# A change to a kernel

A Trainium2 kernel in Tile. Each change is traced through the code before it is run; then its result is given, and at the end why.

## The inputs

From the reference program:

~~~python
D_MODEL = 1024
BATCH = 1
SEQ = 1024
DEPTH = 1
DEC_BATCH = 8
DEC_SEQ = 4
PAST_LEN = 512
PAGE_SIZE = 128
MIX_WIDTH = D_MODEL
ATTN_WIDTH = MIX_WIDTH // 2
SSM_WIDTH = MIX_WIDTH - ATTN_WIDTH
HEAD_DIM = 64
N_HEADS = ATTN_WIDTH // HEAD_DIM
SSM_GROUP = 16
N_GROUPS = SSM_WIDTH // SSM_GROUP
STATE_DIM = 64
D_FF = 4 * D_MODEL
PLE_DIM = 256
Q_BLOCK = 128
IN_WIDTH = 3 * ATTN_WIDTH + N_HEADS + SSM_WIDTH
ALPHA = (2.0 * DEPTH) ** 0.25
BETA = (8.0 * DEPTH) ** -0.25
LN_EPS = 1e-5
FGATE_BIAS = 3.0
DT_MIN = 1e-3
DT_MAX = 1e-1
NEG_INF = -1e30
kernel_name = "fox_s5_parallel_heads_deepnorm_step"
~~~

The reference program's inputs, by name, type and shape:

~~~text
x_prompt: float32 [1, 1024, 1024]
x_sample: float32 [8, 4, 1024]
cache_k: float32 [1, 40, 128, 8, 64]
cache_v: float32 [1, 40, 128, 8, 64]
cache_logf: float32 [1, 40, 128, 8]
state_re: float32 [1, 8, 32, 64]
state_im: float32 [1, 8, 32, 64]
page_table: int32 [8, 4]
p_prompt: float32 [1, 1, 1024, 256]
p_sample: float32 [1, 8, 4, 256]
ln_in_g: float32 [1024]
ln_in_b: float32 [1024]
w_in: float32 [1, 1024, 2056]
b_f: float32 [1, 8]
lam_re: float32 [1, 32, 64]
lam_im: float32 [1, 32, 64]
log_dt: float32 [1, 32]
b_re: float32 [1, 32, 64, 16]
b_im: float32 [1, 32, 64, 16]
c_re: float32 [1, 32, 16, 64]
c_im: float32 [1, 32, 16, 64]
d_skip: float32 [1, 32, 16]
w_glu: float32 [1, 512, 512]
b_glu: float32 [1, 512]
w_out: float32 [1, 1024, 1024]
ln1_g: float32 [1, 1024]
ln1_b: float32 [1, 1024]
w_up: float32 [1, 1024, 4096]
w_down: float32 [1, 4096, 1024]
w_pe: float32 [1, 256, 1024]
w_pg: float32 [1, 1024, 1024]
b_pg: float32 [1, 1024]
ln2_g: float32 [1, 1024]
ln2_b: float32 [1, 1024]
~~~

## The kernel

This version passes the check below. Parts that the changes do not touch are left out, as marked.

~~~python
from contextlib import ExitStack
import numpy as np
import concourse.bass as bass
import concourse.tile as tile
from concourse import mybir
F32 = mybir.dt.float32
F32R = mybir.dt.float32r
I32 = mybir.dt.int32
U32 = mybir.dt.uint32
AF = mybir.ActivationFunctionType
ALU = mybir.AluOpType
AX = mybir.AxisListType
PSUM = bass.MemoryType.PSUM
DRAM = bass.MemoryType.DRAM
D = 1024
T = 1024
NS = 32
NT = T + NS
KD = D // 128
CH = NT // 3
HN = NT // 2
PC = NT // 4
H = 8
HD = 64
AW = 512
# ... lines 26 to 28 left out
NG = 32
GH = 16
FF = 4096
# ... lines 32 to 60 left out
def fox_s5_step(tc, a, o):
    nc = tc.nc
    V, S, G, PE, SY = nc.vector, nc.scalar, nc.gpsimd, nc.tensor, nc.sync
    ctx = ExitStack()
    def pool(name, bufs=1, stack=ctx, side="left", space=None):
# ... lines 66 to 69 left out
    def tt(e, out, x, y, op):
        e.tensor_tensor(out, x, y, op=op)
    def ts(e, out, x, s1, op0, s2=None, op1=None):
# ... lines 73 to 76 left out
    def stt(out, x, s, y, op0, op1):
        V.scalar_tensor_tensor(out=out, in0=x, scalar=s, in1=y, op0=op0, op1=op1)
    def f(x):
        return x.bitcast(F32)
    MUL, ADD, SUB, MAX, MIN = ALU.mult, ALU.add, ALU.subtract, ALU.max, ALU.min
    cp = pool("const")
    dp = pool("dram", space=DRAM)
    wp = pool("wts")
    cur = {}
    def psum(name, **bufs):
        if cur:
            cur["ctx"].close()
        cur["ctx"] = ExitStack()
        cur["pool"] = pool(name, stack=cur["ctx"], space=PSUM)
        cur["bufs"] = bufs
    def bank2(name, tag="w"):
        return cur["pool"].tile([128, 2, 512], F32, tag=tag, name=name, bufs=cur["bufs"][tag])
    def bank(name="x", tag="b"):
        return cur["pool"].tile([128, 512], F32, tag=tag, name=name, bufs=cur["bufs"][tag])
# ... lines 96 to 112 left out
    tiles = [(i * 128, 128) for i in range(8)] + [(T, NS)]
# ... lines 114 to 120 left out
        SY.dma_start(out=t, in_=vec.rearrange("(k p) -> p k", p=128))
# ... lines 122 to 124 left out
        SY.dma_start(out=t, in_=vec.rearrange("(o d) -> o d", o=1).broadcast_to([128, D]))
        return t
    def split(x, hi, lo, e=V):
        S.copy(hi, x)
        tt(e, lo, x, f(hi), SUB)
# ... lines 130 to 133 left out
    def load_w(ap, nk=8):
        raw = wp.tile([128, nk, 128], F32, tag="raw", name="raw", bufs=2)
        SY.dma_start(out=raw, in_=ap.rearrange("(k p) c -> p k c", p=128))
        hi = wp.tile([128, nk, 128], F32R, tag="whi", name="whi", bufs=2)
        lo = wp.tile([128, nk, 128], F32R, tag="wlo", name="wlo", bufs=2)
# ... lines 139 to 149 left out
    def dense(w, x, nk, n=CH, last=CH):
        p2, p1 = bank2("mm2"), bank("mm1")
        mm3([(p2[:, 0, :n], 0, n), (p2[:, 1, :n], n, n), (p1[:, :last], 2 * n, last)], w, x, nk)
        return p2[:, :, :n], p1[:, :last]
    def ln_norm(p, halves, r):
        st = p.tile([128, 2, 6], F32, tag="lnst", name="st", bufs=3)
# ... lines 156 to 158 left out
        V.bn_aggr(out=mv[:r], in_=st[:r])
# ... lines 160 to 169 left out
    with ExitStack() as st0:
        lp = pool("ln0", stack=st0, side="right")
        def load_x(i):
            t0, r = tiles[i]
            xt = lp.tile([128, D], F32, tag="x", name="xt", bufs=4)
# ... lines 175 to 177 left out
        def prep(i):
            xt = xts[i] if i < len(xts) else load_x(i)
# ... lines 180 to 185 left out
        SY.dma_start(out=ident, in_=a["consts"][:, IDENT:IDENT + 128])
        gr = lp.tile([16, 128], F32, name="gr")
# ... lines 188 to 192 left out
        for k in range(0, KD, 2):
            raw = wp.tile([128, 2, AW], F32, tag="raw", name="rawv", bufs=2)
# ... lines 195 to 199 left out
        ps = bank("psg", "f")
# ... lines 201 to 203 left out
        for i, (t0, r) in enumerate(tiles):
# ... lines 205 to 216 left out
            for k in range(0, KD, 4):
                x, hi, lo = (z[:, k:k + 4, :r] if z is hf else z[:, k:k + 4, t0:t0 + r] for z in (hf, hhi, hlo))
# ... lines 219 to 226 left out
            if thin:
                xx = lp.tile([128, KD, 2 * NS], F32R, name="xx")
# ... lines 229 to 249 left out
    SY.dma_start(out=cst[:, TRI:OM], in_=a["consts"][:, TRI:OM])
# ... lines 251 to 259 left out
    with ExitStack() as st1:
# ... lines 261 to 275 left out
        ps = flip()
# ... lines 277 to 281 left out
        SY.dma_start(out=ldt, in_=a["log_dt"].broadcast_to([128, NG]))
# ... lines 283 to 316 left out
        th, mg = small("th"), small("mg")
# ... lines 318 to 322 left out
        S.activation(out=sn, in_=thr, func=AF.Sin)
        S.activation(out=cs, in_=thr, func=AF.Abs)
        S.activation(out=cs, in_=cs, func=AF.Sin, scale=-1.0, bias=hpi)
# ... lines 326 to 370 left out
        p1, p2 = (sc.tile([128, 9, NG], F32, name=n) for n in ("p1", "p2"))
# ... lines 372 to 418 left out
        fr, fh, fl_ = (sc.tile([128, 16], F32, name=n) for n in ("fr", "fh_", "fl_"))
# ... lines 420 to 453 left out
        def operators(m):
# ... lines 455 to 490 left out
            for u in range(2):
                stt(ks[:, u, 0:16], cst[:, I16:I16 + 16], dsk[:, 2 * m + u:2 * m + u + 1], ks[:, u, 0:16], MUL, ADD)
# ... lines 493 to 501 left out
        def chunks(w):
            for c in range(3):
                ps = bank("mmc", ptag[0])[:, :CH]
                mm3([(ps, c * CH, CH)], w, (hhi, hlo), KD)
                yield c, ps
        u_t = {}
        def project_u(m):
# ... lines 509 to 512 left out
            for c, ps in chunks(w):
                n = min(CH, T - c * CH)
                x = ps[:, 0:n].rearrange("p (c l) -> p c l", l=L)
                S.copy(us[:, :, c * step:c * step + n // L].rearrange("p l c -> p c l"), x)
            S.copy(us[:, 4:8, NC:CB].rearrange("p t b -> p b t"),
# ... lines 518 to 524 left out
        def mixer(m):
            ut, q_, pt_, tp = u_t.pop(m), qt.pop(m), pts.pop(m), toep.pop(m)
            q4 = slice(4 * m, 4 * m + 4)
            xs = sp.tile([128, 4, 2, CB], F32, tag="xs", name="xs")
            for q in range(4):
# ... lines 530 to 536 left out
                S.copy(xs[:, q].rearrange("p r c -> p (r c)"), ps[:, 0:2 * CB])
# ... lines 538 to 546 left out
            tt(V, xb, xb, rb, SUB)
# ... lines 548 to 554 left out
            ga, gb = xa, xb
# ... lines 556 to 560 left out
            tt(V, hb, gb, si, MUL)
            tt(V, ra, ga, si, MUL)
            tt(V, rb, gb, co, MUL)
            for g2 in range(2):
                e = slice(g2 * 64, g2 * 64 + 64)
                tt(V, hs[0:64, :, g2, 1:], ha[e], hb[e], SUB)
# ... lines 567 to 592 left out
        SY.dma_start(out=idx, in_=pt32)
        pf = ep.tile([32, 128, H], F32, tag="e", name="pf")
        G.indirect_dma_start(out=pf.rearrange("n t h -> n (t h)"), out_offset=None,
                             in_=a["cache_logf"][0].rearrange("n t h -> n (t h)"),
                             in_offset=bass.IndirectOffsetOnAxis(ap=idx.bitcast(U32), axis=0))
# ... lines 598 to 602 left out
        SY.dma_start(out=c2[:, 0], in_=pfd.rearrange("b h t -> (b h) t"))
        G.memset(c2[:, 1], 1.0)
        pc = ep.tile([64, 512], F32, tag="e", name="pc")
        V.tensor_tensor_scan(out=pc, data0=c2[:, 1], data1=c2[:, 0], initial=0.0, op0=MUL, op1=ADD)
        SY.dma_start(out=pcd, in_=pc)
# ... lines 608 to 612 left out
        SY.dma_start(out=rawf, in_=w_in[:, 3 * AW:3 * AW + H].rearrange("(k p) c -> p k c", p=128))
# ... lines 614 to 616 left out
        tt(V, wf[:, :, 32:40], rawf, f(wf[:, :, 0:8]), SUB)
        bf = sc.tile([8, 1], F32, name="bf")
        SY.dma_start(out=bf, in_=a["b_f"].rearrange("o h -> h o"))
        fx = ep.tile([8, 3, CH], F32, tag="e", name="fx")
        for c in range(3):
            ps = bank("mmf", "b")[0:40, :CH]
            for k in range(KD):
                for i, x in enumerate((hhi, hlo)):
                    PE.matmul(ps, lhsT=wf[:, k], rhs=x[:, k, c * CH:(c + 1) * CH],
                              start=(k == 0 and i == 0), stop=(k == KD - 1 and i == 1))
            S.copy(fx[:, c], ps[32:40])
            stt(fx[:, c], ps[0:8], bf, fx[:, c], ADD, ADD)
        fxf = fx.rearrange("p c n -> p (c n)")
        ps = flip()
        for i, (t0, r) in enumerate(tiles):
# ... lines 632 to 635 left out
        S.copy(A[:, 0:64], ps[:, 0:64])
        S.copy(A[0:NS, 64:72], ps[0:NS, 64:72])
        S.activation(out=B, in_=A, func=AF.Abs)
        S.activation(out=B, in_=B, func=AF.Exp, scale=-1.0)
        ts(V, C, B, 1.0, ADD)
        S.activation(out=Dd, in_=C, func=AF.Ln)
        stt(B, C, 1.0, B, SUB, SUB)
        V.reciprocal(C, C)
        tt(V, B, B, C, MUL)
        tt(V, Dd, Dd, B, SUB)
        stt(A, A, 0.0, Dd, MIN, SUB)
        SY.dma_start(out=a["o_fp"].rearrange("(i p) h -> p i h", p=128),
                     in_=A[:, 0:64].rearrange("p (i h) -> p i h", h=8))
        SY.dma_start(out=a["o_fs"], in_=A[0:NS, 64:72])
        lf = ep.tile([8, NT], F32, tag="e", name="lf")
        for u in range(3):
# ... lines 652 to 659 left out
            S.copy(lf[:, u * 512:u * 512 + w_], ps[0:8, 0:w_])
        SY.dma_start(out=lfd.rearrange("b h t -> h b t"), in_=lf[:, T:NT].rearrange("p (b t) -> p b t", t=4))
# ... lines 662 to 664 left out
        V.tensor_tensor_scan(out=c_, data0=one, data1=lf[:, 0:T], initial=0.0, op0=MUL, op1=ADD)
        cx = ep.tile([128, T], F32R, tag="e", name="cx")
        S.copy(cx[0:8], c_)
        tt(V, cx[32:40], c_, f(cx[0:8]), SUB)
# ... lines 669 to 675 left out
        def project_k(m):
            w = load_w(w_in[:, AW + 128 * m:AW + 128 * (m + 1)])
            ke = ep.tile([128, NT], F32, tag="e", name="ke")
            for c, ps in chunks(w):
# ... lines 680 to 682 left out
                S.copy(ke[:, cs_], ps)
                V.tensor_copy(kh, ke[:, cs_])
                tt(V, kl, ke[:, cs_], f(kh), SUB)
                SY.dma_start(out=kkd[0, 128 * m:128 * m + 128, cs_], in_=f(kh))
                SY.dma_start(out=kkd[1, 128 * m:128 * m + 128, cs_], in_=f(kl))
            G.tensor_copy(ks_t[:, m], ke[:, T:NT])
            cs_ = slice(128 * m, 128 * m + 128)
            for u in range(3):
# ... lines 691 to 697 left out
                if u < 2:
                    S.copy(kt.rearrange("p i c -> p (i c)"), p2_)
                    SY.dma_start(out=a["o_kp"].rearrange("(i p) c -> p i c", p=128)[:, 4 * u:4 * u + 4, cs_], in_=kt)
                else:
                    kt = ep.tile([NS, 128], F32, tag="kts", name="kts", bufs=1)
                    S.copy(kt, p2_[0:NS, 0:128])
                    SY.dma_start(out=a["o_ks"][:, cs_], in_=kt)
        def project_q(m):
            w = load_w(w_in[:, 128 * m:128 * (m + 1)])
            for c, ps in chunks(w):
# ... lines 708 to 711 left out
                stt(ql, ps, -0.125, f(qh), MUL, SUB)
# ... lines 713 to 715 left out
        def last_states():
# ... lines 717 to 721 left out
            S.copy(so[:, 0:2].rearrange("p u c -> p (u c)"), ps[:, 0:256])
            S.copy(so[0:NG, 2], ps[0:NG, 256:384])
            for ri, nm in enumerate(("re", "im")):
                cs_ = slice(ri * 64, ri * 64 + 64)
                G.dma_start(out=a["o_s%ss" % nm].rearrange("(u b) g p -> (b g) u p", u=2), in_=so[:, 0:2, cs_])
# ... lines 727 to 738 left out
    psum("psB", s=3, t=2, o=1, f=2)
    ptag[0] = "f"
    qctx, actx, h1bctx, h1ctx, smctx, gctx = (ExitStack() for _ in range(6))
# ... lines 742 to 744 left out
    def slot(j, d=F32R):
# ... lines 746 to 759 left out
        SY.dma_start(out=f(qb[0:64]), in_=qd[1, hs_, 0:T])
        SY.dma_start(out=f(kb[0:64]), in_=kkd[0, hs_, 0:T])
        SY.dma_start(out=f(qb[64:68]), in_=cad[h, 0:4])
        SY.dma_start(out=f(kb[64:68]), in_=cad[h, 4:8])
# ... lines 764 to 766 left out
        SY.dma_start(out=vs_[h], in_=vd[0:T].rearrange("(i p) c -> p i c", p=128)[:, :, h * 64:h * 64 + 64])
    def weights(h):
        qa, qb, ka, kb = ins_.pop(h)
        nm = ap_.tile([128, 8], F32, tag="nm", name="nm")
        for i in range(8):
# ... lines 772 to 774 left out
            ss = []
            if nb == 2:
                nm1 = ap_.tile([128, 1], F32, tag="nm1", name="nm1")
            for c in range(nb):
                ps = bank("ss", "s")[:, 0:n]
# ... lines 780 to 782 left out
                ss.append(ps)
# ... lines 784 to 789 left out
            for c, ps in enumerate(ss):
# ... lines 791 to 793 left out
            yield
    def values(h):
        hs_ = slice(h * 64, h * 64 + 64)
        vr = vs_.pop(h)
        vv = ap_.tile([128, 8, 2, HD], F32R, tag="vv", name="vv")
        V.tensor_copy(vv[:, :, 0], vr)
        tt(G, vv[:, :, 1], vr, f(vv[:, :, 0]), SUB)
        for u in range(2):
            po = bank("po", "o")
            for j in range(4 * u + 4):
                i0 = max(j, 4 * u)
                n = 512 * (u + 1) - 128 * i0
                t = bank("tw", "t")[:, 0:n]
# ... lines 807 to 811 left out
                S.copy(pe, t)
                V.tensor_copy(ph, pe)
                tt(G, pl, pe, f(ph), SUB)
# ... lines 815 to 818 left out
                yield
            ol = ap_.tile([64, 512], F32, tag="ol", name="ol", bufs=1)
            S.copy(ol, po[64:128])
# ... lines 822 to 825 left out
    def fill(t):
        bgt[1] += t
        while bg and bgt[0] < bgt[1]:
            x = next(bg[0], None)
            if x is None:
                bg.pop(0)
            else:
                bgt[0] += x
    def sample(bp):
        def page():
            t = bp.tile([128, AW], F32, tag="pg", name="pg", bufs=6)
            i, z = todo.pop(0)
            if z == "cache_k":
                pvs[i] = SY.value_load(idr[0:1, i:i + 1], min_val=0, max_val=a["cache_k"].shape[1] - 1)
            pv = pvs[i] if z == "cache_k" else pvs.pop(i)
            SY.dma_start(out=t, in_=a[z][0][bass.DynSlice(pv, 1)].rearrange("n t h d -> (n t) (h d)"))
            pages.append(t)
        st = slot(0, F32)
        qbd = st[:, 0:1024].rearrange("p (b k c) -> p b k c", b=8, k=4)
        om_c, vsm = st[:, 1024:1536], st[0:NS, 1536:2048]
        SY.dma_start(out=om_c, in_=a["consts"][:, OM:END])
        SY.dma_start(out=vsm, in_=vd[T:NT])
        idr = bp.tile([1, 32], I32, name="idr", bufs=1)
        SY.dma_start(out=idr, in_=pt32.rearrange("n w -> w n"))
        st = slot(1, F32)
        cc, nc_ = st[0:64, 0:516], st[0:64, 516:1032]
        p, pT = st[:, 1032:1548], st[:, 1548:2060].rearrange("p (g c) -> p g c", g=4)
        SY.dma_start(out=cc[:, 0:512], in_=pcd)
        l4 = bp.tile([64, 2, 4], F32, name="l4", bufs=1)
        SY.dma_start(out=l4[:, 0], in_=lfd.rearrange("b h t -> (b h) t"))
        G.memset(l4[:, 1], 1.0)
        V.tensor_tensor_scan(out=cc[:, 512:516], data0=l4[:, 1], data1=l4[:, 0], initial=0.0, op0=MUL, op1=ADD)
# ... lines 858 to 867 left out
        for _ in range(6 - 1):
            page()
        yield 0.0
        for half in range(2):
            sel = cst[0:64, SEL + half * 128:SEL + half * 128 + 128]
            ps = bank("ssm", "f")
            PE.matmul(ps, lhsT=sel, rhs=nc_[:, 0:512], start=True, stop=False, skip_group_check=True)
            for g in range(4):
                kT = slot(2 + g % 2, F32)[:, 0:2048].rearrange("p (a b c) -> p a b c", a=4, b=4)
                for b4 in range(4):
                    kp = pages.pop(0)
                    if todo:
                        page()
                    t = bank("tk", "f").rearrange("p (k c) -> p k c", k=4)
# ... lines 882 to 885 left out
                    else:
                        S.copy(kT[:, b4], t)
                    yield 0.45
# ... lines 889 to 893 left out
                yield 0.95
            pn = bank("ssn", "f")[:, 0:8]
            PE.matmul(pn[:, 4:8], lhsT=sel, rhs=cc[:, 512:516], start=True, stop=False, skip_group_check=True)
            PE.matmul(pn[:, 0:4], lhsT=sel, rhs=nc_[:, 512:516], start=False, stop=False, skip_group_check=True)
            for b4 in range(4):
                rows = slice(b4 * 32, b4 * 32 + 32)
                b = half * 4 + b4
                for hp_ in range(4):
                    last = hp_ == 3 and b4 == 3
                    PE.matmul(pn[rows, 0:4], lhsT=qbd[:, b, hp_], rhs=ks_t[:, hp_, 4 * b:4 * b + 4], start=False,
                              stop=last, tile_position=(0, b4 * 32), skip_group_check=True)
            yield 0.9
# ... lines 906 to 910 left out
            stt(p[:, 512:516], pn[:, 0:4], cq1, cst[:, NM:NM + 4], ADD, ADD)
            nm = bp.tile([128, 1], F32, tag="nm", name="nm")
            V.tensor_reduce(out=nm, in_=p, axis=AX.X, op=MAX, negate=True)
# ... lines 914 to 917 left out
            yield 0.0
            t = bank("tpp", "f")
            for g in range(4):
                PE.transpose(t[:, g * 128:g * 128 + 128], p[:, g * 128:g * 128 + 128], ident)
            S.copy(pT.rearrange("p g c -> p (g c)"), t)
# ... lines 923 to 925 left out
            t = bank("tpe", "f")
            PE.transpose(t[0:32, 0:128], pe.rearrange("p b t -> p (b t)"), ident)
            pnT = bp.tile([32, 128], F32, tag="pnT", name="pnT")
            S.copy(pnT, t[0:32, 0:128])
            yield 0.6
            po = bank("po", "f")
            for g in range(5):
                vps = [pages.pop(0) for b4 in range(4)] if g < 4 else [vsm] * 4
# ... lines 934 to 937 left out
                for _ in range(4):
                    if todo:
                        page()
                yield 0.95
            om = bp.tile([128, AW], F32, tag="om", name="om", bufs=1)
            tt(V, om, po, om_c, MUL)
            t = bank("tpo", "f")
# ... lines 945 to 947 left out
            yield 0.3
            S.copy(oT[:, :, half * 16:half * 16 + 16], t[:, 0:64].rearrange("p (k c) -> p k c", k=4))
        SY.dma_start(out=mixd[0:AW, T:NT].rearrange("(k p) c -> p k c", p=128), in_=oT)
# ... lines 951 to 954 left out
    gp.tile([128, NT], F32, tag="mo", name="mo")
    def load_y(m):
# ... lines 957 to 963 left out
        ys.append(t)
    def glu():
        def load_g(m):
            raw, hi, lo = (wp.tile([128, 4, 256], d, tag=t, name=t, bufs=2)
                           for t, d in (("raw", F32), ("whi", F32R), ("wlo", F32R)))
            SY.dma_start(out=raw, in_=a["w_glu"][0][:, 256 * m:256 * m + 256].rearrange("(k p) c -> p k c", p=128))
            split(raw, hi, lo, V)
            return hi, lo
        w = [load_g(0), load_g(1)]
        yield 0.0
        y = []
        for m in range(4):
            if m % 2 == 0:
                sl = [slot(m + j).rearrange("p (m n) -> p m n", m=2) for j in range(2)]
            y.append([x[:, m % 2] for x in sl])
            split(ys[m], *y[m])
            yield 0.0
        for m in range(4):
            hi, lo = (x[:, :, m % 2 * 128:m % 2 * 128 + 128] for x in w[m // 2])
# ... lines 983 to 985 left out
            pgs = [bank("mmg", t) for t in "ffo"] if m == 0 else [None] * 3
            for k in range(4 if m == 0 else 0):
                for (c0, n), ps in zip(cuts, pgs):
                    for i, (wt, xt) in enumerate(((hi, 0), (hi, 1), (lo, 0))):
                        PE.matmul(ps[:, :n], lhsT=wt[:, k], rhs=y[k][xt][:, c0:c0 + n], start=(k == 0 and i == 0), stop=(k == 3 and i == 2))
                yield 1.39
            for (c0, n), ps in zip(cuts, pgs):
                if m:
                    ps = bank("mmg", "f")
                    for k in range(4):
                        for i, (wt, xt) in enumerate(((hi, 0), (hi, 1), (lo, 0))):
                            PE.matmul(ps[:, :n], lhsT=wt[:, k], rhs=y[k][xt][:, c0:c0 + n], start=(k == 0 and i == 0), stop=(k == 3 and i == 2))
                S.activation(out=sg[:, c0:c0 + n], in_=ps[:, :n], func=AF.Tanh, scale=0.5, bias=bglu[:, m:m + 1])
                yield 1.85 if m else 0.0
            ts(V, sg, sg, 0.5, MUL, 0.5, ADD)
            mo = gp.tile([128, NT], F32, tag="mo", name="mo")
# ... lines 1002 to 1004 left out
            tt(V, mo[:, T:NT].rearrange("p (b t) -> p b t", t=4), yv[:, NC:CB, 4:8], sv[:, NC:CB, 4:8], MUL)
# ... lines 1006 to 1008 left out
    def steps(n):
        for _ in range(n):
            next(ahead, None)
# ... lines 1012 to 1027 left out
    for h in range(H - 1):
        for j, _ in enumerate(values(h)):
# ... lines 1030 to 1037 left out
    for j in range(4):
        next(vals)
# ... lines 1040 to 1047 left out
    def load_wo(k, p, q, e=V):
        hi, lo = (p.tile([128, D], F32R, name=f"wo{n}{k}") for n in "hl")
        raw = q.tile([128, D], F32, tag="raw" if q is wp else "z", name="rawo", bufs=2 if q is wp else 3)
        SY.dma_start(out=raw, in_=a["w_out"][0][k * 128:(k + 1) * 128])
        split(raw, hi, lo, e)
        wo[k] = hi, lo
# ... lines 1054 to 1058 left out
    def load_mx(i):
        mx = wp.tile([128, KD, 128], F32, tag="raw", name="mx", bufs=2)
        t0, r = tiles[i]
        SY.dma_start(out=mx[:, 4:8, :r], in_=mixv[:, 4:8, t0:t0 + r])
        return mx, [wp.tile([128, KD, 128], F32R, tag=t, name=t, bufs=2) for t in ("whi", "wlo")]
    def half(i, k0):
        t0, r = tiles[i]
        if k0:
            mxs[i] = load_mx(i)
            pss[i] = [bank("pso", t) for t in ("ss", "so")[order.index(i) % 2]]
        mx, (mh_, ml_) = mxs[i]
        ks_ = slice(k0, k0 + 4)
        S.copy(mh_[:, ks_, :r], mx[:, ks_, :r])
        lo = mh_[:, ks_, r:2 * r] if t0 == T else ml_[:, ks_, :r]
        tt(V, lo, mx[:, ks_, :r], f(mh_[:, ks_, :r]), SUB)
        for k in range(k0, k0 + 4):
            for c, ps in enumerate(pss[i]):
                cs_ = slice(c * 512, (c + 1) * 512)
                for j, (x, w) in enumerate(((mh_, wo[k][0]), (mh_, wo[k][1]), (ml_, wo[k][0]))):
# ... lines 1078 to 1084 left out
            yield
    rbs = {}
    def load_rb(i, rb=None):
        t0, r = tiles[i]
        if t0 < T:
            rb = wop.tile([128, 4, 128], F32, tag="rb", name="rb", bufs=2) if rb is None else rb
# ... lines 1091 to 1094 left out
    def load_at(i):
        t0, r = tiles[i]
        mx = mxs[i][0]
        SY.dma_start(out=mx[:, 0:4, :r], in_=mixv[:, 0:4, t0:t0 + r])
        if t0 < T:
            rb = rbs.pop(i)
# ... lines 1101 to 1104 left out
    t = bank("trl", "t")[0:64, 0:128]
    PE.transpose(t, rl.rearrange("p h i -> p (h i)"), ident)
    rlt = ap_.tile([64, 128], F32, name="rlt", bufs=1)
    S.copy(rlt, t)
    SY.dma_start(out=rld.rearrange("h (i c) -> (h i) c", c=128), in_=rlt)
# ... lines 1110 to 1112 left out
    for j, _ in enumerate(vals):
        if j % 2:
            next(ssm, None)
# ... lines 1116 to 1119 left out
    for k in range(4):
        load_wo(k, wop, op, V)
        next(ssm, None)
        fill(.5)
    for _ in ssm:
# ... lines 1125 to 1127 left out
    ub = {(kh, 0): [h1p.tile([128, 4, HN], F32R, name=f"u{n}{kh}") for n in "hl"] for kh in range(2)}
    pend = []
    def gate(w, th, tag):
        pss = []
        for c in range(2):
            ps = bank("mmg", tag)[:, 0:PC]
            for k in range(KD):
                xh, xl = (x[:, k % 4, c * PC:(c + 1) * PC] for x in ub[k // 4, th])
                for n, (wt, xt) in enumerate(((w[0], xh), (w[0], xl), (w[1], xh))):
                    PE.matmul(ps, lhsT=wt[:, k], rhs=xt, start=(k == 0 and n == 0), stop=(k == KD - 1 and n == 2))
            pss.append(ps)
        return pss
    def finish():
        z, t0, r = pend.pop(0)
        u_ = op.tile([128, KD, 128], F32, tag="u", name="u", bufs=1)
        for c in range(2):
            pt_ = bank("psh", "t").rearrange("p (k c) -> p k c", k=4)
# ... lines 1145 to 1153 left out
        for kh in range(2):
            for th, lo, hi in ((0, t0, min(t0 + r, HN)), (1, max(t0, HN), t0 + r)):
                if lo < hi:
                    x = u_[:, 4 * kh:4 * kh + 4, lo - t0:hi - t0]
                    uh, ul = (z[:, :, lo - HN * th:hi - HN * th] for z in ub[kh, th])
                    V.tensor_copy(uh, x)
                    tt(V, ul, x, f(uh), SUB)
    for n, i in enumerate(order):
        t0, r = tiles[i]
        ht = op.tile([128, D], F32, tag="ht", name="ht")
        SY.dma_start(out=ht[:r], in_=hd[t0:t0 + r])
        if 0 < n < 8:
            x = order[n + 1]
            for _ in half(x, 4):
# ... lines 1168 to 1170 left out
        for _ in half(i, 0):
            fill(.5)
        if i == 3:
            fill(1e9)
            ub.update({(kh, 1): [slot(2 - 2 * kh + j)[:, 0:4 * HN].rearrange("p (k n) -> p k n", k=4) for j in range(2)]
                       for kh in range(2)})
        z = op.tile([128, D], F32, tag="z", name="z", bufs=3)
        for c, ps in enumerate(pss.pop(i)):
            cs_ = slice(c * 512, (c + 1) * 512)
            if t0 == T:
                fold(z[:r, cs_], ps, op)
            stt(z[:r, cs_], ht[:r, cs_], ALPHA, z[:r, cs_] if t0 == T else ps[:r], MUL, ADD)
        nb, rs = ln_norm(op, [z[:r, :512], z[:r, 512:]], r)
        S.activation(out=z[:r], in_=z[:r], func=AF.Identity, scale=rs[:r], bias=nb[:r])
        pend.append((z, t0, r))
        if n == 8:
            finish()
            wg = [load_w(a["w_pg"][0][:, 128 * m:128 * m + 128]) for m in range(2)]
            psg = [gate(wg[m], 0, "fs"[m]) for m in range(2)]
        if len(pend) > 1:
            finish()
    while pend:
        finish()
# ... lines 1194 to 1200 stand in the diff
    with ExitStack() as st1:
        pp = pool("gate", stack=st1)
        def load_we(m):
            raw, hi, lo = (pp.tile([128, 2, 128], d, tag=n, name=n, bufs=2) for n, d in (("wer", F32), ("weh", F32R), ("wel", F32R)))
            SY.dma_start(out=raw, in_=a["w_pe"][0][:, 128 * m:128 * m + 128].rearrange("(k p) c -> p k c", p=128))
            split(raw, hi, lo)
            return hi, lo
        pet = [pp.tile([128, 2, NT], F32R, name=f"pet{n}") for n in "hl"]
        def embed():
            praw = [wp.tile([128, 4, 256], F32, tag="raw", name="praw", bufs=2) for j in range(2)]
            ps_ = pp.tile([NS, 256], F32, name="ps_")
            for j in range(2):
                SY.dma_start(out=praw[j], in_=a["p_prompt"][0, 0].rearrange("(i p) c -> p i c", p=128)[:, 4 * j:4 * j + 4])
            SY.dma_start(out=ps_, in_=a["p_sample"][0].rearrange("b t d -> (b t) d"))
            for u in range(3):
                c0, n = u * 512, min(512, NT - u * 512)
                for k in range(2):
                    ps = bank("pspt", "s")[:, 0:n]
                    for i, (t0, r) in enumerate(tiles[4 * u:4 * u + 4]):
                        x = praw[u][:, i] if u < 2 else ps_
                        PE.transpose(ps[:, i * 128:i * 128 + r], x[:r, k * 128:k * 128 + 128], ident[:r, :r])
                    split(ps, *(x[:, k, c0:c0 + n] for x in pet))
        for m in range(8):
            w = load_w(a["w_pg"][0][:, 128 * m:128 * m + 128]) if m > 1 else wg[m]
            if m < 4:
                x, y = [pp.tile([128, 2, HN], F32, tag=f"x{j}", name="x") for j in range(2)]
            sg = pp.tile([128, NT], F32, tag="sg", name="sgp", bufs=2)
            for th in range(2):
                for c, ps in enumerate(psg[m] if m < 2 and not th else gate(w, th, "ftfsfs"[2 * min(m, 2) + th])):
                    S.activation(out=sg[:, th * HN + c * PC:th * HN + (c + 1) * PC], in_=ps, func=AF.Sigmoid, bias=bpg[:, m:m + 1])
# ... lines 1231 to 1233 left out
            for z in range(4):
                ps = bank("mme", "otts"[z])[:, 0:PC]
                mm3([(ps, z * PC, PC)], we, pet, 2)
                g = sg[:, z * PC:(z + 1) * PC]
                tt(V, g, ps, g, MUL)
            h1 = pp.tile([128, 2, HN], F32, tag="h1", name="h1t", bufs=1)
            for th in range(2):
                uh, ul = ub[m // 4, th]
                tt(G, h1[:, th], f(uh[:, m % 4]), f(ul[:, m % 4]), ADD)
            stt(sg, h1.rearrange("p a n -> p (a n)"), ALPHA, sg, MUL, ADD)
            G.dma_start(out=accd[m], in_=sg)
            if m < 4:
                k = m
                for th in range(2):
                    for kh, z in enumerate((x, y)):
                        uh, ul = ub[kh, th]
                        tt(G, z[:, th], f(uh[:, k]), f(ul[:, k]), ADD)
                x11, x12, x21, x22 = x[:, 0], x[:, 1], y[:, 0], y[:, 1]
                tt(G, x11, x12, x11, SUB)
                tt(G, x12, x22, x12, SUB)
                tt(G, x22, x22, x11, SUB)
                tt(G, x21, x21, x22, SUB)
                for t, (hi, lo) in zip((x11, x22, x12, x21), (tb[j] for j in range(4))):
                    split(t, hi[:, k], lo[:, k])
    h1bctx.close()
    def sums(p, x11, x12, x21, x22, n):
        s1, s2, s3, s4 = (p.tile([128, 4 if p is up_ else n, 128], F32, tag=f"s{j}", name="s")[:, 0:n] for j in range(4))
        tt(G, s1, x21, x22, ADD)
        tt(G, s2, s1, x11, SUB)
        tt(G, s3, x11, x21, SUB)
        tt(G, s4, x12, s2, SUB)
        return s1, s2, s3, s4
    def ring(p, x, n, bufs, e=V):
        x_ = p.tile([128, 2, 4 if p is up_ else n, 128], F32R, tag="a", name="a", bufs=bufs)[:, :, 0:n]
        split(x, x_[:, 0], x_[:, 1], e)
        return x_[:, 0], x_[:, 1]
    def wraw():
        return (wp.tile([128, 8, 128], d, tag=t, name=t, bufs=2)
                for t, d in (("raw", F32), ("whi", F32R), ("wlo", F32R)))
    def product(ps, w, x, n, start):
# ... lines 1274 to 1322 stand in the diff
        raw, hi, lo = wraw()
        for j, z in enumerate((2 * gr, 2 * gr + NP_)):
            for dh in range(2):
                d0 = (4 * dh + m) * 128
                SY.dma_start(out=q(raw, j, dh),
                             in_=a["w_down"][0][z * 128:z * 128 + 256, d0:d0 + 128].rearrange("(k p) c -> p k c", p=128))
        return raw, hi, lo
# ... lines 1330 to 1338 stand in the diff
    with ExitStack() as st1:
# ... lines 1340 to 1387 stand in the diff
                    evac(n)
# ... lines 1389 to 1418 stand in the diff
    pacc.update({m: pap.tile([128, 8, HN], F32, name=f"pacc{m}") for m in (2, 3, 1)})
    acc = [pacc[m % 4][:, P2 + m // 4 * 2:P4 + m // 4 * 2].rearrange("p a n -> p (a n)") for m in range(KD)]
    def combine(m):
        x = pacc[m]
# ... lines 1423 to 1467 stand in the diff
        late, zs = [], []
        for c0, c1, ts_ in ((792, NT, (7, 8)), (HN, 792, (5, 6)), (256, HN, (2, 3, 4)), (0, 256, (0, 1))):
            th = c0 // HN
            pst = [bank2("psf") for i in ts_]
            st = [lp.tile([128, 2, 6], F32, tag=f"st{n}", name="st") for n in range(len(ts_))]
            def transposes(k):
                for i, ps, x in zip(ts_, pst, st):
                    t0, r = tiles[i]
                    PE.transpose(ps[:r, k // 4, (k % 4) * 128:(k % 4) * 128 + 128], acc[k][:, t0:t0 + r], ident)
                    if k % 4 == 3:
                        V.bn_stats(out=x[:r, k // 4, :], in_=ps[:r, k // 4])
            ms = (0, 4, 1, 5, 2, 6, 3, 7) if c1 == NT else range(KD)
            mst = ExitStack()
            if c1 == NT:
                mst.enter_context(tc.manual_schedule(engines={mybir.EngineType.DVE}))
            for n, m in enumerate(ms):
                ps = bank("mml")[:, :c1 - c0]
                for fh in range(2):
                    w, x = ws[m % 4][m // 4][fh], xs_[th][fh]
                    for k in range(2):
                        for j, (wt, xt) in enumerate(((w[0], x[0]), (w[0], x[1]), (w[1], x[0]))):
                            PE.matmul(ps, lhsT=wt[:, k], rhs=xt[:, k, c0 - th * HN:c1 - th * HN],
                                      start=(fh + k + j == 0), stop=(fh + k == 2 and j == 2))
                o = acc[m][:, c0:c1]
                tt(V, o, ps, o, ADD)
                if c1 == NT and ms[n] + 1 in range(2, 4):
# ... lines 1494 to 1498 left out
            mst.close()
            nr = []
            for i, x in zip(ts_, st):
                r = tiles[i][1]
                mv, rs, nb = (lp.tile([128, n], F32, tag=f"{t}{i % 3}", name=t) for t, n in (("mv", 2), ("rs", 1), ("nb", 1)))
                V.bn_aggr(out=mv[:r], in_=x[:r])
                ts(V, rs[:r], mv[:r, 1:2], EPS, ADD)
                tt(G, rs[:r], rs[:r], mh[:r], ALU.pow)
                if c0:
                    stt(nb[:r], mv[:r, 0:1], -1.0, rs[:r], MUL, MUL)
                else:
                    ts(V, nb[:r], mv[:r, 0:1], -1.0, MUL)
                nr.append((nb, rs))
            for g in late:
                g()
# ... lines 1514 to 1520 stand in the diff
                        d = slice(512 * h, 512 * h + 512)
                        S.activation(out=z[:r, d], in_=ps[:r, h], func=AF.Identity, scale=rs[:r], bias=nb[:r])
                    def affine(z=z, o=o, r=r):
                        for h in range(2):
                            d = slice(512 * h, 512 * h + 512)
                            tt(V, z[:r, d], z[:r, d], g_b[:r, d], MUL)
                            tt(G, z[:r, d], z[:r, d], b_b[:r, d], ADD)
                        SY.dma_start(out=o, in_=z[:r])
                    late.append(affine)
                    continue
                for h in range(2):
                    d = slice(512 * h, 512 * h + 512)
                    stt(z[:r, d], ps[:r, h], nb[:r], g_b[:r, d], ADD, MUL)
                    zs.append((z[:r, d], rs[:r], b_b[:r, d], o[:, d]))
            if c0 == 0:
                for n, (z, rs, b, o) in enumerate(zs):
# ... lines 1537 to 1539 left out
                    else:
                        stt(z, z, rs, b, MUL, ADD)
# ... lines 1542 to 1550 left out
_OUTS = [("o_yp", (T, D), (1, T, D)), ("o_ys", (NS, D), (8, 4, D)),
# ... lines 1552 to 1555 left out
def kernel(**inputs):
# ... lines 1557 to 1560 left out
    for name in _INS + ["consts"]:
# ... lines 1562 to 1565 left out
        a[name] = nc.dram_tensor(f"in_{name}_dram", x.shape, mybir.dt.from_np(x.dtype), kind="ExternalInput").ap()
    for name, shape, _ in _OUTS:
        a[name] = nc.dram_tensor(f"out_{name}_dram", shape, F32, kind="ExternalOutput").ap()
# ... lines 1569 to 1571 left out
    return tuple(np.asarray(r.results[0][f"out_{name}_dram"]).reshape(out) for name, _, out in _OUTS)
~~~

## The check

Each version is built for the chip and then run in the instruction-level simulator with its race detector on. The run must end, and the outputs must be finite and agree with the reference within bounds. A version can fail by a data race, a semaphore race, a deadlock, NaN or inf, wrong values, a read of memory that it has not written, or a refusal by the build. The simulator fills memory that was never written with NaN and refuses most reads of bytes that still belong to an earlier tile. Tile gives a tile its slot at its first write; tiles of one tag take their slots in the order in which the code first writes them, while other ready work may be reordered; a deadlock over slots is found when the kernel is built.

## Change 1, to the kernel above

~~~diff
--- before.py
+++ after.py
@@ -1194,7 +1194,7 @@
     woctx.close()
     smctx.close()
     accd = [dp.tile([128, NT], F32, name=f"accd{i}") for i in range(KD)]
-    gd = [dp.tile([256, NT], F32, name=f"gd{i}") for i in range(FF // 256)]
+    gd = [dp.tile([128, 7 if i < FF // 512 - 1 else 4, 2, HN], F32, name=f"gd{i}") for i in range(FF // 512)]
     tctx = ExitStack()
     tp_ = pool("comb", stack=tctx, side="right")
     tb = {j: [tp_.tile([128, 4, HN], F32R, name=f"t{n}{j}") for n in "hl"] for j in (3, 0, 1, 2)}
@@ -1274,49 +1274,27 @@
         for k in range(n):
             for j, (wt, xt) in enumerate(((w[0], x[0]), (w[0], x[1]), (w[1], x[0]))):
                 for p in range(2):
-                    PE.matmul(ps[p][:, :PC], lhsT=wt[:, k], rhs=xt[:, k, p * PC:(p + 1) * PC],
+                    PE.matmul(ps[:, p, :PC], lhsT=wt[:, k], rhs=xt[:, k, p * PC:(p + 1) * PC],
                               start=(start and k == 0 and j == 0), stop=(k == n - 1 and j == 2), skip_group_check=True)
-    psum("psU", a=2, c=2, b=4)
+    psum("psU", a=1, c=1, b=2)
     xs_ = (ub[0, 0], tb[1], ub[1, 0], tb[0], tb[2], ub[1, 1], tb[3])
     NP_ = FF // 256
     NG_ = NP_ // 2
     P1, P6, P7, P5, P2, P3, P4, P8 = range(8)
     pacc, gn = {}, [0]
     dnctx = ExitStack()
-    def gslot(shape):
-        n = gn[0] % 3
+    def xslot():
+        n = (6, 7, 0, 1, 8, 9, 2, 3, 10, 11, 4, 5)[gn[0] % 12]
         gn[0] += 1
-        return dn.tile(shape, F32, tag=f"g{n}", name="g")
-    def put(x, e=V):
-        xx = dn.tile([128, 2, 2, HN], F32R, tag="x", name="x", bufs=8)
-        split(x, xx[:, 0], xx[:, 1], e)
-        return xx[:, 0], xx[:, 1]
-    def gload(gr):
-        res = []
-        for z in (gr, gr + NG_):
-            g = gslot([128, 2, NT])
-            SY.dma_start(out=g, in_=gd[z].rearrange("(k p) t -> p k t", p=128))
-            res += [g[:, :, 0:HN], g[:, :, HN:NT]]
-        return res
-    def gprep(xs_, x11, x12, x21, x22):
-        xs_[P1] = put(x11)
+        return dn.tile([128, 2, 2, HN], F32R, tag=f"x{n}", name="x")
+    def put(gr, c):
+        xx = xslot()
+        SY.dma_start(out=f(xx[:, 1]), in_=gd[gr][:, c])
         yield
-        tt(G, x11, x12, x11, SUB)
-        xs_[P2] = put(x21)
-        yield
-        xs_[P3] = put(x22)
-        yield
-        xs_[P5] = put(x11)
-        tt(G, x12, x22, x12, SUB)
-        yield
-        xs_[P7] = put(x12, V)
-        tt(G, x22, x22, x11, SUB)
-        yield
-        xs_[P6] = put(x22)
-        tt(G, x21, x21, x22, SUB)
-        yield
-        xs_[P4] = put(x21, V)
-        yield
+        S.copy(xx[:, 0], f(xx[:, 1]))
+        tt(V, xx[:, 1], f(xx[:, 1]), f(xx[:, 0]), SUB)
+        yield xx[:, 0], xx[:, 1]
+    PO = (P1, P2, P3, P5, P7, P6, P4)
     def q(x, fh, dh):
         return x.rearrange("p (f k h) c -> p f k h c", f=2, k=2)[:, fh, :, dh]
     def dload(gr, m):
@@ -1330,9 +1308,10 @@
     def accload(m):
         for u in range(2):
             SY.dma_start(out=pacc[m][:, P2 + 2 * u:P4 + 2 * u], in_=accd[m + 4 * u].rearrange("p (a n) -> p a n", a=2))
-    def dsums(p, w, bufs):
+    def dsums(p, w, bufs, ss=None):
         raw, hi, lo = w
-        ss = sums(p, q(raw, 0, 0), q(raw, 1, 0), q(raw, 0, 1), q(raw, 1, 1), 2)
+        if ss is None:
+            ss = sums(p, q(raw, 0, 0), q(raw, 1, 0), q(raw, 0, 1), q(raw, 1, 1), 2)
         s1, s2, s3, s4 = (ring(p, x, 2, bufs, G) for x in ss)
         x11, x12, x22 = ((q(hi, fh, dh), q(lo, fh, dh)) for fh, dh in ((0, 0), (1, 0), (1, 1)))
         return (P1, x11), (P2, x12), (P3, s4), (P5, s1), (P7, s3), (P6, s2), (P4, x22)
@@ -1340,48 +1319,65 @@
         up_ = pool("up", stack=st1)
         for i in range(NP_):
             r0, hi, lo = wraw()
-            tl = lambda n: [up_.tile([128, PC], F32, tag=f"{n}{p}", name=n) for p in range(2)]
-            ca, cb = (up_.tile([128, NT], F32, tag=n, name=n) for n in ("ca", "cb"))
-            p1, p5, u2, v = (tl(n) for n in ("p1", "p5", "u2", "v"))
+            p1, p5, u2, v = (up_.tile([128, HN], F32, tag=n, name=n) for n in ("p1", "p5", "u2", "v"))
+            c4, e4 = (up_.tile([128, 4, HN], F32, tag=n, name=n) for n in ("c4", "e4"))
             r1 = up_.tile([128, KD, 128], F32, tag="raw", name="raw1", bufs=2)
             for z, raw in ((i, r0), (i + NP_, r1)):
                 SY.dma_start(out=raw, in_=a["w_up"][0][:, z * 128:z * 128 + 128].rearrange("(k p) c -> p k c", p=128))
             split(r0, hi, lo)
             s1, s2, s3, s4 = sums(up_, r0[:, 0:4], r0[:, 4:8], r1[:, 0:4], r1[:, 4:8], 4)
-            s2, s1, s3, s4, x22 = (ring(up_, x, 4, 7) for x in (s2, s1, s3, s4, r1[:, 4:8]))
+            s2, s1, s3, s4, x22 = (ring(up_, x, 4, 5) for x in (s2, s1, s3, s4, r1[:, 4:8]))
             ws = [(hi[:, 0:4], lo[:, 0:4]), s2, (hi[:, 4:8], lo[:, 4:8]), s1, s3, s4, x22]
-            last = i == NP_ - 1
-            pa, pb, pc = ([bank(n, n[1]) for p in range(2)] for n in ("pa", "pb", "pc"))
-            at = lambda x, h, p: x[:, h * HN + p * PC:h * HN + (p + 1) * PC]
+            last, direct = i == NP_ - 1, i >= NP_ - 2
+            pa, pb, pc = (bank2(n, n[1]) for n in ("pa", "pb", "pc"))
+            x12, x11, x21, x22 = (c4[:, j] for j in range(4))
+            sq = lambda x: S.activation(out=x, in_=x, func=AF.Square)
+            relu = lambda o, x: S.activation(out=o, in_=x, func=AF.Relu)
+            def pv_(x):
+                return x.rearrange("p (a n) -> p a n", a=2)
             def evac(n):
-                for p in range(2):
-                    if n == 0:
-                        S.copy(p1[p], pa[p][:, :PC])
-                    elif n == 1:
-                        tt(V, u2[p], pb[p][:, :PC], p1[p], ADD)
-                    elif n == 2:
-                        S.copy(at(ca, 0, p), pa[p][:, :PC])
-                    elif n == 3:
-                        S.copy(p5[p], pc[p][:, :PC])
-                    elif n == 4:
-                        tt(V, v[p], pb[p][:, :PC], p1[p], ADD)
-                        tt(G, at(cb, 1, p), v[p], p5[p], ADD)
-                    elif n == 5:
-                        tt(V, at(ca, 1, p), pc[p][:, :PC], u2[p], ADD)
-                    else:
-                        tt(V, at(cb, 0, p), (pd if last else pb)[p][:, :PC], (v if last else p1)[p], ADD)
+                if n == 0:
+                    S.copy(pv_(p1), pa[:, :, :PC])
+                elif n == 1:
+                    tt(V, pv_(u2), pb[:, :, :PC], pv_(p1), ADD)
+                elif n == 2:
+                    relu(pv_(x11), pa[:, :, :PC])
+                elif n == 3:
+                    S.copy(pv_(p5), pc[:, :, :PC])
+                elif n == 4:
+                    tt(V, pv_(v), pb[:, :, :PC], pv_(p1), ADD)
+                    tt(G, x22, v, p5, ADD)
+                elif n == 5:
+                    tt(V, pv_(x12), pc[:, :, :PC], pv_(u2), ADD)
+                else:
+                    tt(V, pv_(x21), (pd if last else pb)[:, :, :PC], pv_(v if last else p1), ADD)
             def square(h):
-                z, c = ((i, ca), (i + NP_, cb))[h]
-                stt(c, c, 0.0, c, MAX, MUL)
-                return (SY if last else G).dma_start(out=gd[z // 2][z % 2 * 128:z % 2 * 128 + 128], in_=c)
+                if h == 0:
+                    relu(x22, x22)
+                    sq(x22)
+                    relu(x12, x12)
+                    sq(c4[:, 0:2])
+                    if not direct:
+                        tt(V, e4[:, 0], x12, x11, SUB)
+                        tt(V, e4[:, 1], x22, x12, SUB)
+                        tt(V, e4[:, 2], x22, e4[:, 0], SUB)
+                    return
+                relu(x21, x21)
+                sq(x21)
+                if direct:
+                    return (SY if last else G).dma_start(out=gd[i // 2][:, :, i % 2], in_=c4)
+                G.dma_start(out=gd[i // 2][:, 0:3, i % 2], in_=c4[:, 1:4])
+                tt(V, e4[:, 3], x21, e4[:, 2], SUB)
+                G.dma_start(out=gd[i // 2][:, 3:7, i % 2], in_=e4)
             if not last:
                 for n in (0, 2, 1, 3, 4, 5, 6) if i == 0 else (0, 1, 3, 2, 4, 5, 6):
                     product((pa, pb, pa, pc, pb, pc, pb)[n], ws[n], xs_[n], 4, n in (0, 1, 3))
                     evac(n)
-                square(0)
+                    if n == 5:
+                        square(0)
                 square(1)
                 continue
-            pd = [bank("pb", "b") for p in range(2)]
+            pd = bank2("pb", "b")
             for n in (3, 0, 1, 2, 4, 5, 6):
                 product((pa, pb, pa, pc, pb, pc, pd)[n], ws[n], xs_[n], 4, n in (0, 1, 3, 6))
                 if n < 4:
@@ -1389,30 +1385,31 @@
             tctx.close()
             h1ctx.close()
             dn = pool("down", stack=dnctx, side="right")
-            for n in (2, 0, 1):
-                dn.tile([128, 2, NT], F32, tag=f"g{n}", name="g")
-            for n in range(4):
-                dn.tile([128, 2, 2, HN], F32R, tag="x", name="x", bufs=8)
             pacc[0] = dn.tile([128, 4 * L * CB], F32, name="pacc0")[:, 0:8 * HN].rearrange("p (j n) -> p j n", j=8)
+            for n in range(12):
+                dn.tile([128, 2, 2, HN], F32R, tag=f"x{n}", name="x")
+            w, w1 = dload(0, 0), dload(0, 1)
+            st = [put(0, c) for c in range(7)]
+            for x in st:
+                next(x)
             xs_ = {}
-            st = gprep(xs_, *gload(0))
-            w, w1 = dload(0, 0), dload(0, 1)
+            accload(0)
             with tc.manual_schedule(engines={mybir.EngineType.Activation, mybir.EngineType.DVE}):
-                for c in "pp4pwp5sap6pbp":
+                for c in "ppwspp4pp5ap6b":
                     if c == "p":
-                        next(st)
+                        xs_[PO[len(xs_)]] = next(st.pop(0))
                     elif c == "w":
                         split(*w)
+                        ss = sums(up_, *(q(w[0], fh, dh) for fh, dh in ((0, 0), (1, 0), (0, 1), (1, 1))), 2)
                     elif c == "s":
-                        ws = dsums(up_, w, 7)
+                        ws = dsums(up_, w, 5, ss)
                     elif c == "a":
-                        tc.keep_in_program_order(square(0))
-                        accload(0)
+                        square(0)
                     elif c == "b":
                         tc.keep_in_program_order(square(1))
                     else:
                         evac(int(c))
-    psum("psD", b=8)
+    psum("psD", b=4)
     dctx = ExitStack()
     dw = pool("downw", stack=dctx)
     pap = pool("pacc", stack=dctx)
@@ -1423,45 +1420,53 @@
         for n, (o, z) in enumerate(((P6, P1), (P2, P1), (P3, P5), (P7, P6), (P3, P6), (P4, P7), (P8, P5), (P8, P7))):
             tt((V, G, G, V, V, V, G, G)[n], x[:, o], x[:, o], x[:, z], ADD)
     for gr in range(NG_ - 1):
-        if gr:
-            xs_ = {}
-            with tc.issue_after(ins):
-                for _ in gprep(xs_, *gload(gr)):
-                    pass
+        st = [put(gr + 1, c) for c in (range(7) if gr < NG_ - 2 else (0, 3, 1, 2))]
+        ahead_, nx = [], []
+        def nload():
+            if st:
+                next(st[0])
+                ahead_.append(st.pop(0))
+        def nput():
+            if ahead_:
+                nx.append(next(ahead_.pop(0)))
         for m in range(4):
             if gr or m:
                 w = dload(gr, m) if gr or m > 1 else w1
                 if gr == 0:
                     accload(m)
                 split(*w)
-                ws = dsums(dw, w, 8)
-                if gr == 0 and m == 1:
-                    ins = [i for i in nc.cur_bb.bb.instructions if i.engine == mybir.EngineType.Pool][-1]
-            for j, w in ws:
-                ps = [bank("pd") for p in range(2)]
+                ws = dsums(dw, w, 4)
+            for _ in range((2, 2, 1, 0)[m]):
+                nload()
+            for n, (j, w) in enumerate(ws):
+                ps = bank2("pd", "b")
                 product(ps, w, xs_[j], 2, True)
-                for p in range(2):
-                    o = pacc[m][:, j, p * PC:(p + 1) * PC]
-                    if gr == 0 and j < P2:
-                        S.copy(o, ps[p][:, :PC])
-                    else:
-                        tt(V, o, ps[p][:, :PC], o, ADD)
+                o = pacc[m][:, j].rearrange("p (a n) -> p a n", a=2)
+                if gr == 0 and j < P2:
+                    S.copy(o, ps[:, :, :PC])
+                else:
+                    tt(V, o, ps[:, :, :PC], o, ADD)
+                if m == 3 and n < 2:
+                    nload()
+                if n in (3, 5):
+                    nput()
             if gr == NG_ - 2 and m < 2:
                 combine(m)
-    x11, x12, x21, x22 = gload(NG_ - 1)
-    xs_ = {th: (put(x), put(y)) for th, x, y in ((1, x12, x22), (0, x11, x21))}
+        while ahead_:
+            nput()
+        xs_ = dict(zip(PO, nx)) if gr < NG_ - 2 else {1: nx[0:2], 0: nx[2:4]}
     ws = []
     for m in range(4):
         raw, hi, lo = dload(NG_ - 1, m)
-        if m < 2:
-            split(raw, hi, lo)
-            ws.append([[(q(hi, fh, dh), q(lo, fh, dh)) for fh in range(2)] for dh in range(2)])
-        else:
-            ws.append([[ring(dw, q(raw, fh, dh), 2, 8, G if m == 3 else V) for fh in range(2)] for dh in range(2)])
+        if m > 1:
+            x = xslot().rearrange("p a k n -> p (a k n)")
+            hi, lo = (x[:, z * 1024:z * 1024 + 1024].rearrange("p (k c) -> p k c", c=128) for z in range(2))
+        split(raw, hi, lo, G if m == 3 else V)
+        ws.append([[(q(hi, fh, dh), q(lo, fh, dh)) for fh in range(2)] for dh in range(2)])
     psum("psL", w=3, b=2)
     with ExitStack() as st1:
         lp = pool("ln2", 2, stack=st1)
-        gb = gslot([128, 2, NT])
+        gb = f(xslot()).rearrange("p a k n -> p (a k n)")[:, 0:2 * D].rearrange("p (a n) -> p a n", a=2)
         for j, x in enumerate((a["ln2_g"][0], a["ln2_b"][0])):
             SY.dma_start(out=gb[:, j, 0:D], in_=x.rearrange("(o d) -> o d", o=1).broadcast_to([128, D]))
         g_b, b_b = gb[:, 0, 0:D], gb[:, 1, 0:D]
@@ -1514,7 +1519,7 @@
             late = []
             for i, ps, (nb, rs) in zip(ts_, pst, nr):
                 t0, r = tiles[i]
-                z = dn.tile([128, 2, 2, HN], F32, tag="x", name="z", bufs=8).rearrange("p a k n -> p (a k n)")[:, 0:D]
+                z = f(xslot()).rearrange("p a k n -> p (a k n)")[:, 0:D]
                 o = tok_rows(a["o_yp"], a["o_ys"], t0, r)
                 if c0:
                     for h in range(2):
~~~

### Trace

1. The hunks, in order.
 - `gd` becomes 8 DRAM tiles `[128, 7 or 4, 2, 528]`.
 - `product` writes `ps[:, p, :PC]`. `psU` becomes a=1, c=1, b=2 double banks.
 - `gslot`, `gload` and `gprep` give way to `xslot` (12 tags, 1 buffer each) and the generator `put`.
 - `dsums` takes `ss`. The up loop gets `c4` and `e4`, Relu and Square on ScalarE, and rings of 5.
 - The hand-over string, `psD` b=4, the prefetching down loop, rings of 4, the last weights, `gb` and `z` all move to `xslot`.

2. PSUM. `bank2` is `[128, 2, 512]` fp32, two banks. `psU` is (1+1+2)*2 = 8 banks and `psD` is 4*2 = 8. In `ps[:, p, :PC]`, PC = 264, so each matmul stays in one bank and each p has its own. One `start` therefore does not clear the other half's bits. Group starts (n = 0, 1, 3, and 6 for `pd`) are unchanged. The evacuations have one PSUM input each, on VectorE or ScalarE. The GpSimd add `tt(G, x22, v, p5, ADD)` is all SBUF, as the Trainium skill's PSUM page requires of that engine.

3. Do the stored terms match the old ones? `c4` is ordered x12, x11, x21, x22. `c4[:, 1:4]` goes to slots 0..2, giving x11, x21, x22 = P1, P2, P3. `e4` goes to slots 3..6: x12-x11, x22-x12, x22-e0, x21-e2. The removed `gprep` made P5 = x12-x11, P7 = x22-x12, P6 = x22-P5, P4 = x21-P6. `PO = (P1, P2, P3, P5, P7, P6, P4)` agrees.

4. Is every quadrant rectified and squared once? x11 gets Relu at evac(2). x22 and x12 get Relu in `square(0)`, then `sq(x22)` and `sq(c4[:, 0:2])`, which covers x12 and x11. x21 is handled in `square(1)`. Non-last trips call `square(0)` at n == 5, after n = 2 and n = 4 in both orders, including i = 0. The differences come after the squares. For i = 14 and 15, `direct` stores all four rows into `gd[7]`, whose second dimension is 4, so the shapes match.

5. Names. `x22` is first the ring weight, then a `c4` view; `ws` is built before the rebinding. `evac` uses the late names, and nothing rebinds them before the hand-over ends. `xs_ = {}` comes after the last `product` of i = 15.

6. Hand-over string "ppwspp4pp5ap6b": p occurs 2+2+2+1 = 7 times, matching seven generators already advanced past the DMA. Does program order on ScalarE and VectorE make a cycle? The `x` slots wait for products of i = 15 on PE, at most for all of them. PE needs evac 0, 1 and 3, traced earlier, and no evac 4..6: pb's second read is at n=4, n=6 goes to `pd`, and n=5 follows evac 3. So PE finishes alone. The four new rings in a tag of 5 wait only for those products. `a` waits on GpSimd's x22, which waits on evac 4, earlier in the string. No cycle appears.

7. `put` loads raw values into `f(xx[:, 1])`, copies to `xx[:, 0]`, then subtracts in place. The DMA, ScalarE read and VectorE overwrite hit one tile, so Tile orders them. The in-place operands coincide exactly. DRAM reads of `gd` follow its tracked writes. For `c4` and `e4` with one buffer, the next trip's first write waits for the store DMA.

8. Slots in the down loop. Group 0 takes positions 0..6 of 12; group 1 takes 7..11, then 0 and 1 again, which hold P1 and P2 of group 0. Five loads come in m = 0, 1, 2 as 2+2+1. The sixth and seventh come at m == 3 after the products of n = 0 (P1) and n = 1 (P2), their last readers. Since 7g+12 is the position of 7g, this holds for every group. `xslot` runs at the first `next`, so numbering follows load order. `nput` at n = 3, 5 gives 2+2+1+2 = 7 entries in PO order.

9. Last trip, gr = 6: `(0, 3, 1, 2)` loads x12, x22, x11, x21, and `{1: nx[0:2], 0: nx[2:4]}` matches the old halves. Slot indices are 49..52, positions 1..4. The weights for m = 2, 3 take positions 5 and 6, whose tenants are group 5's last and group 6's P1, both finished.

10. Could `gb` or `z` overwrite live operands? `gb` is index 55, position 7. The nine `z` are 56..64: tiles 7, 8 take 8, 9; tiles 5, 6 take 10, 11; tiles 2, 3, 4 take 0, 1, 2; tiles 0, 1 take 3, 4. Positions 1, 2 hold the th = 1 pair, whose last use is the second block (c0 = HN). Positions 3, 4 hold the th = 0 pair, last read in the final block's matmuls, traced before those `z`. The weights at 5, 6 and `gb` at 7 are never reused. Each reuse is ordered after its readers.

11. Views: the flat slot is 2112 elements; hi takes 0..1023, lo 1024..2047, and `gb` and `z` need 2048 and 1024. All fit. `wraw`'s unused hi and lo, like `e4` for direct trips, are never written, so they take no slot.

12. Accumulation: `accload(0)` now precedes the hand-over and fills P2..P8; at gr = 0 the loop copies j < P2 and adds the rest. Nothing unwritten is added to.

13. Space.
 - In the up phase `up` grows by 16896-8448-8192 = 256 bytes.
 - `dn` goes from 92928 to 101376 bytes beside `pacc0`, so +8448.
 - In the down phase `dw` rings shrink by 4*2048 = 8192, so +256 net there.
 - With L = 8 and CB = 136 (inferred), `pacc0` is 17408. Up hand-over: 24576 (`wp`) + 62208 (`up`) + 118784 (`dn`) = 205568. Old down phase: 24576+20480+50688+110336 = 206080, and that passed. The new down phase is 206336 against about 212992.
 - The constants pool and part of `ln2` are left out, so the sum cannot be closed; growth over a passing peak is 256 bytes.

14. The removed `issue_after(ins)` block was an ordering hint for GpSimd work that no longer exists, and no printed line uses `ins` afterwards. Rings of 4 in `dw` match four rings per m, each freed by products already issued.

15. Weighing: no fault was found. The riskiest new access is the reuse of P1's and P2's slots for prefetch, closed by `if m == 3 and n < 2: nload()` following the `product`. The remaining risk is the 256 bytes of space and manual ordering against left-out lines. The forecast is that the version passes.

Verdict before the run: it passes the check (chance of passing: 82 in 100).

### Result

The version passed the check. It also gave the right result on a Trainium2 chip.

## Why change 1 passed

A near version deadlocked:

~~~text
DeadlockException: Deadlock detected!
Tile a_16170 (needed by I-16171, InstTensorCopy from kernel.py::128) is waiting for a slot of tag 'a' (without tag= or offset=, a tile's tag is its name) of pool 'downw' (bufs=4); all of that tag's slots are held by a_16151, a_16154, a_16157, a_16160.
If the tiles on a line above must be live at the same time, raise bufs= for their tag or give some of them another tag.
  line 1574, in kernel: with tile.TileContext(nc, schedule_with_timeline_sim=True) as tc:
~~~

From that version to this one:

~~~diff
--- before.py
+++ after.py
@@ -1459,9 +1459,9 @@
     for m in range(4):
         raw, hi, lo = dload(NG_ - 1, m)
-        if m < 2:
-            split(raw, hi, lo)
-            ws.append([[(q(hi, fh, dh), q(lo, fh, dh)) for fh in range(2)] for dh in range(2)])
-        else:
-            ws.append([[ring(dw, q(raw, fh, dh), 2, 4, G if m == 3 else V) for fh in range(2)] for dh in range(2)])
+        if m > 1:
+            x = xslot().rearrange("p a k n -> p (a k n)")
+            hi, lo = (x[:, z * 1024:z * 1024 + 1024].rearrange("p (k c) -> p k c", c=128) for z in range(2))
+        split(raw, hi, lo, G if m == 3 else V)
+        ws.append([[(q(hi, fh, dh), q(lo, fh, dh)) for fh in range(2)] for dh in range(2)])
     psum("psL", w=3, b=2)
     with ExitStack() as st1:
~~~

The easiest place to break is the last set of weights. `ws` collects all four m before `psum("psL", w=3, b=2)`, and each later column block reads `ws[m % 4][m // 4][fh]`, so every hi/lo pair stays live to the final matmuls. The rule comes from the code and the message: tiles live together need as many slots.

In the near version m = 2 and m = 3 each wrote four rings, `ring(dw, q(raw, fh, dh), 2, 4, ...)`: 8 live tiles in tag `a` of `bufs=4`. The message shows a_16151, a_16154, a_16157, a_16160 holding all four slots, likely those of m = 2, and a_16170 waiting, likely the first of m = 3. Its copy at kernel.py::128 is the `S.copy(hi, x)` in `split`. The slots free only after matmuls that come later than that copy. The kernel before the change had 8 slots for these 8 rings.

Here `x = xslot()...` gives m = 2 and m = 3 one slot each, with hi and lo as views at 0 and 1024 of 2112 elements. They are indices 53 and 54, positions 5 and 6 of 12. `gb` then takes position 7 and the nine `z` take 8 to 11 and 0 to 4, so neither is reused. For m = 0 and 1 the pairs fill the two buffers of `whi` and `wlo`; m = 2 and 3 never write theirs.

The trace in hindsight. Steps 9 and 10 decided it: the weights sit at positions 5 and 6, and no later `xslot` call returns to them. Step 14 counted four rings per m in the group loop, which is right, but the trace never set eight live weight rings against four slots, the fault this version avoids; nor did it count the `whi` and `wlo` pairs that m = 0 and 1 hold to the end. Step 13's byte counts recompute to 205568, 206080 and 206336, but rested on inferred L and CB and on left-out pools; the passing build settles the space. The pass also closes step 15's remaining doubt about the manual order, and the chip run gave the right result.

To carry over. When a change shrinks the `bufs` of a ring, look for every other user of that tag and count the tiles that stay live until a later loop reads them, as with the last weights in `ws`, which needed eight slots where the group loop needed four.
